# A change to a kernel

A Trainium2 kernel in raw Bass. Each change is traced through the code before it is run; then its result is given, and at the end why.

## The inputs

From the reference program:

~~~python
D_MODEL = 1024
BATCH = 1
SEQ = 1024
DEPTH = 1
DEC_BATCH = 8
DEC_SEQ = 1
PAST_LEN = 8192
PAGE_SIZE = 128
N_META = 16
MIX_WIDTH = D_MODEL
CONV_CH = MIX_WIDTH // 2
CONV_WIDTH = 3
RET_HEADS = 4
QK_DIM = (MIX_WIDTH // 2) // RET_HEADS
V_DIM = (MIX_WIDTH // 2) // RET_HEADS
RET_WIDTH = RET_HEADS * V_DIM
CHUNK = 128
D_FF = 4 * D_MODEL
ROPE_BASE = 10000.0
EPS = 1e-6
IN_WIDTHS = (CONV_CH, CONV_CH, CONV_CH, RET_HEADS * QK_DIM, RET_HEADS * QK_DIM, RET_WIDTH, RET_WIDTH)
IN_TOTAL = sum(IN_WIDTHS)
SPLITS = tuple(int(s) for s in np.cumsum(IN_WIDTHS)[:-1])
kernel_name = "hymba_conv_retention_decode_step"
_drawn_inputs = setup_inputs
def setup_inputs(seed: int = 0) -> dict:
    key = jax.random.key(seed)
    ks = jax.random.split(key, 16)
    f32 = jnp.float32
    return {
        "x_prompt": jax.random.normal(ks[0], (BATCH, SEQ, D_MODEL), f32),
        "x_sample": jax.random.normal(ks[1], (DEC_BATCH, DEC_SEQ, D_MODEL), f32),
        "cache_conv": jax.random.normal(ks[2], (DEPTH, DEC_BATCH, CONV_WIDTH - 1, CONV_CH), f32),
        "state_ret": 0.5 * jax.random.normal(ks[3], (DEPTH, DEC_BATCH, RET_HEADS, QK_DIM, V_DIM), f32),
        "meta_tokens": jax.random.normal(ks[4], (N_META, D_MODEL), f32),
        "norm_mix": 1.0 + 0.02 * jax.random.normal(ks[5], (DEPTH, D_MODEL), f32),
        "w_in": jax.random.normal(ks[6], (DEPTH, D_MODEL, IN_TOTAL), f32) * D_MODEL ** -0.5,
        "conv_w": jax.random.normal(ks[7], (DEPTH, CONV_WIDTH, CONV_CH), f32) * CONV_WIDTH ** -0.5,
        "w_out": jax.random.normal(ks[8], (DEPTH, MIX_WIDTH, D_MODEL), f32) * MIX_WIDTH ** -0.5,
        "norm_mlp": 1.0 + 0.02 * jax.random.normal(ks[9], (DEPTH, D_MODEL), f32),
        "w_up": jax.random.normal(ks[10], (DEPTH, D_MODEL, D_FF), f32) * D_MODEL ** -0.5,
        "w_down": jax.random.normal(ks[11], (DEPTH, D_FF, D_MODEL), f32) * D_FF ** -0.5,
        "norm_final": 1.0 + 0.02 * jax.random.normal(ks[12], (D_MODEL,), f32),
    }
def setup_inputs(seed=0):
    import zlib
    import numpy as np
    out = dict(_drawn_inputs(seed))
    spreads = {}
    factors = {'norm_mlp': 3.573, 'norm_final': 2.859}
    for name, (base, spread) in spreads.items():
        noise = np.random.default_rng([zlib.crc32(name.encode()), seed]).standard_normal(out[name].shape)
        drawn = base * np.exp(spread * noise) if base else spread * noise
        out[name] = __import__('jax').numpy.asarray(drawn.astype(out[name].dtype))
    for name, factor in factors.items():
        out[name] = (out[name] * factor).astype(out[name].dtype)
    return out
~~~

## The kernel

This version passes the check below. Parts that the changes do not touch are left out, as marked.

~~~python
from contextlib import ExitStack
import concourse.bass as bass
import numpy as np
from concourse import mybir
from concourse.alu_op_type import AluOpType as ALU
F32 = mybir.dt.float32
F32R = mybir.dt.float32r
ACT = mybir.ActivationFunctionType
P = 128
D = 1024
META = 16
SEQ = 1024
SAMPLES = 8
# ... lines 14 to 18 left out
KT = D // P
PROMPT = META + SEQ
COLS = PROMPT + SAMPLES
XT = -(-COLS // P)
LAST = COLS - (XT - 1) * P
CHUNKS = XT - 1
SQ = 32
NT = 3
TW = (COLS - META) // NT
START = [META + TW * t for t in range(NT)]
INUNITS = 6
CH = D // 2
# ... lines 31 to 42 left out
TQ = HALF // 2
# ... lines 44 to 48 left out
BANK = (0, 1, 0, 1, 2, 1, 2)
# ... lines 50 to 101 left out
def program(nc, io):
    ctx = ExitStack()
    with ctx:
        place = [16512]
        def at(name, shape, dt, offset):
            return nc.alloc_sbuf_tensor_at(name, [P, *shape], dt, offset=offset)
        def region(size):
            here = place[0]
            place[0] = here + -(-size // 32) * 32
            assert place[0] <= 229344, place[0]
            return here
        def sem(name):
            return ctx.enter_context(nc.semaphore(name))
        W4 = 4 * COLS
# ... lines 116 to 127 left out
        q_rot = at("q_rot", [COLS], F32, o + XT * CH * 4 + W4)
# ... lines 129 to 135 left out
        w = region(4 * 4096)
        w_raw = at("w_raw", [4, 1024], F32, w)
        w2 = region(4 * 4096)
        w_both = at("w_both", [2, 2, 1024], F32R, w2)
        w_hi, w_lo = w_both[:, :, 0, :], w_both[:, :, 1, :]
        rstd_at = region(W4)
        rstd_b = at("rstd_b", [COLS], F32, rstd_at)
        t = region(3 * W4 + XT * P * 4 + 2 * 4096)
        x_raw = at("x_raw", [3, D], F32, t)
        cu = at("cu", [COLS], F32, t)
        u_n = at("u_n", [COLS], F32, t + W4)
        o_tok = at("o_tok", [CHUNKS, P], F32, t + 2 * W4)
        q_dec = at("q_dec", [COLS], F32, t + 2 * W4 + XT * P * 4)
        state = at("state", [SAMPLES, P], F32, t + 3 * W4 + XT * P * 4)
        v_bc = at("v_bc", [SAMPLES, P], F32, t + 3 * W4 + XT * P * 4 + 4096)
        r1, r2 = region(8 * (START[0] + TW)), region(8 * (START[0] + TW))
        rot1 = at("rot1", [2, START[0] + TW], F32, r1)
        rot2 = at("rot2", [2, START[0] + TW], F32, r2)
        prm_raw = at("prm_raw", [P], F32, r2)
        c_rows = at("c_rows", [CH], F32, r1)
        x_blk = [at(f"x_blk{i}", [KT, 4, SQ], F32, t + 3 * W4 + XT * P * 4 + 4096 * i) for i in range(2)]
        k_tok = at("k_tok", [CHUNKS, P], F32, w + 3 * 4096)
        kA_sq = at("kA_sq", [SQ + CH], F32, t + 2 * W4)
        kB_sq = at("kB_sq", [CH], F32, t + 2 * W4 + 4 * (SQ + CH))
        S = at("S", [P], F32, region(512))
        mask = at("mask", [HEADS, P], F32, region(2048))
        dec = at("dec", [HEADS, P], F32, region(2048))
        hsc = at("hsc", [HEADS, 8], F32, region(128))
        ident_at = region(512)
# ... lines 165 to 175 stand in the diff
        s_msk = at("s_msk", [2, P], F32, spare)
        v_tail = at("v_tail", [P], F32, spare + 1024)
        k_meta = at("k_meta", [P], F32, spare + 1536)
        smp = region(128)
        o_smp, sq_smp, std_smp, r_smp = (at(n, [SAMPLES], F32, smp + 32 * i) for i, n in enumerate(("o_smp", "sq_smp", "std_smp", "r_smp")))
# ... lines 181 to 226 left out
        ssq_p, eps_p = small[:, 98:99], small[:, 99:100]
# ... lines 228 to 235 left out
        h_dram = nc.dram_tensor("h_dram", (P, KT, COLS - META), F32, kind="Internal").ap()
        s_dram = nc.dram_tensor("s_dram", (COLS - META,), F32, kind="Internal").ap()
        rx_dram = nc.dram_tensor("rx_dram", (COLS,), F32, kind="Internal").ap()
        r_dram = nc.dram_tensor("r_dram", (COLS - META,), F32, kind="Internal").ap()
        kA_dram = nc.dram_tensor("kA_dram", (P, SQ + CH), F32, kind="Internal").ap()
        kB_dram = nc.dram_tensor("kB_dram", (P, CH), F32, kind="Internal").ap()
        o_dram = nc.dram_tensor("o_dram", (P, CHUNKS * P), F32, kind="Internal").ap()
        m_dram = nc.dram_tensor("m_dram", (UNITS, P, 7, HALF), F32, kind="Internal").ap()
        pair = [ctx.enter_context(nc.psum_tensor(f"pair{i}", [P, 2, 512], F32)) for i in range(4)]
# ... lines 245 to 250 stand in the diff
        ident_in, norm_in, prm_in, tab_in = sem("ident_in"), sem("norm_in"), sem("prm_in"), sem("tab_in")
        vs_out, state_in = sem("vs_out"), sem("state_in")
        sq_moved, kB_moved = sem("sq_moved"), sem("kB_moved")
        state_out, S_out, conv_out = sem("state_out"), sem("S_out"), sem("conv_out")
        y_stored = [sem(f"y_stored{i}") for i in range(4)]
# ... lines 256 to 262 left out
        rot_added, q_ready, u_ready, gate_ready = sem("rot_added"), sem("q_ready"), sem("u_ready"), sem("gate_ready")
        conv_done = sem("conv_done")
        score_done, masked, ktok_ready = sem("score_done"), sem("masked"), sem("ktok_ready")
        turned = sem("turned")
        o_done, o_read, Sinc_done, S_ready = sem("o_done"), sem("o_read"), sem("Sinc_done"), sem("S_ready")
        std_ready, o_normed, yT_done, y_ready = sem("std_ready"), sem("o_normed"), sem("yT_done"), sem("y_ready")
        ksmp_ready, state_dec, state_new = sem("ksmp_ready"), sem("state_dec"), sem("state_new")
        smp_done, smp_read = sem("smp_done"), sem("smp_read")
        silu_done, vtail_ready = sem("silu_done"), sem("vtail_ready")
# ... lines 272 to 667 left out
        def _(act):
# ... lines 669 to 676 left out
            def x_high(i, halves=(0, 1)):
# ... lines 678 to 682 left out
                for hf in halves:
                    act.wait_ge(xT_done, 2 * min(i, BLK[0]) + hf + 1)
                    src = XT_B[i % 2][hf][:, :].rearrange("p (k c) -> p k c", c=P)[:, :, 0:rows_of(i)]
                    if i == XT - 1:
                        s.activation(x_end[:, 4 * hf:4 * hf + 4, 0:LAST], src, ACT.Copy)
                        s.activation(x_end[:, 4 * hf:4 * hf + 4, LAST:32], src[:, :, 0:32 - LAST], ACT.Copy)
                        for c0, c1, r0 in ENDS:
                            ins = s.activation(x_hi[:, 4 * hf:4 * hf + 4, c0:c1], src[:, :, r0:r0 + c1 - c0], ACT.Copy)
                    else:
                        ins = s.activation(x_hi[:, 4 * hf:4 * hf + 4, c0:c1], src, ACT.Copy)
                    ins.then_inc(xhi_done, 1)
            for i in range(XT):
# ... lines 695 to 697 left out
                if i == 0:
                    x_high(0, (0,))
                    act.wait_ge(prm_t, 1)
                    s.activation(prm[:, 0:KT], SMP_B[:, 0:KT], ACT.Copy).then_inc(prm_ready, 1)
                    act.wait_ge(prm_ready, 1)
                    for k in range(KT):
# ... lines 704 to 706 left out
                        s.activation(wv_hi[:, k, :], unit(k // 2, 2)[:, k % 2, :], ACT.Copy, scale=prm[:, GMIX + k:GMIX + k + 1]).then_inc(w_high, 1)
                    act.wait_ge(prm_t, 2)
                    s.activation(prm[:, KT:PROWS], SMP_B[:, KT:PROWS], ACT.Copy).then_inc(prm_ready, 1)
# ... lines 710 to 720 left out
            s.activation(r_rows[0:XT, :], SMP_B[0:XT, 0:P], ACT.Copy).then_inc(prm_ready, 1)
            act.wait_ge(prm_ready, 3)
            act.dma_start(rx_dram[META:PROMPT].rearrange("(c p) -> c p", p=P), r_rows[0:CHUNKS, :]).then_inc(rx_moved, 16)
            for c0, c1, r0 in ENDS:
                act.dma_start(rx_dram[c0:c1].unsqueeze(0), r_rows[CHUNKS:XT, r0:r0 + c1 - c0]).then_inc(rx_moved, 16)
# ... lines 726 to 728 left out
            act.dma_start(rstd_b[:, :], rx_dram[0:COLS].unsqueeze(0).to_broadcast([P, COLS])).then_inc(rx_moved, 16)
            act.wait_ge(main_read, G_IN)
            act.dma_start(io["v_smp"], v[META:LAST, XT - 1, :]).then_inc(vs_out, 16)
            def retention(h, step):
                if step > 0:
                    c = step - 1
                    act.wait_ge(o_done, CHUNKS * h + c + 1)
                    s.activation(o_tok[:, c, :], O_B[:, 0:P], ACT.Copy)
                    s.activation(O_B[:, P:2 * P], O_B[:, 0:P], ACT.Square, accum_out=ms_o[:, c:c + 1]).then_inc(o_read, 1)
                    act.wait_ge(o_read, CHUNKS * h + c + 1)
                if step in (-1, 2):
                    c0, src = (0, kA_sq[:, SQ:SQ + CH]) if step < 0 else (4, kB_sq[:, :])
                    if step < 0:
                        wait_alone(act, sq_moved, MOVED0 + 176 * h + 96)
                        s.activation(k_meta[0:META, :], k_meta[0:META, :], ACT.Copy,
# ... lines 744 to 746 left out
                    s.activation(k_tok[:, c0:c0 + 4, :].rearrange("p c (b s) -> p b c s", s=SQ), src.rearrange("p (b c s) -> p b c s", b=4, s=SQ), ACT.Copy,
                                 scale=hsc[:, bass.ds(h, 1), KDEC:KDEC + 1].rearrange("p a b -> p (a b)")).then_inc(ktok_ready, 1)
            def y_high(parts, l):
                c0, c1 = cols(l)
                for k0, k1 in parts:
                    ins = s.activation(y_hi[:, k0:k1, l, :], y_raw[:, k0:k1, c0:c1], ACT.Copy)
                ins.then_inc(yhi_done, 1)
            def head(h, last):
                for n in range(INUNITS):
                    if n + 1 < INUNITS or not last:
# ... lines 757 to 760 left out
                    for t in range(NT):
# ... lines 762 to 764 left out
                        if j == 4:
                            act.wait_ge(rot_added, 6 * h + 3)
                            s.activation(k_smp, k_rot[:, PROMPT:COLS], ACT.Copy, scale=SCALE).then_inc(ksmp_ready, 1)
                            s.activation(v_tail[0:META, :].unsqueeze(1), v[0:META, XT - 1:XT, bass.ds(h * P, P)], ACT.Copy).then_inc(vtail_ready, 1)
                        if j == 5:
                            wait_alone(act, state_in, 32 * h + 32)
                            s.activation(state[:, :, :], state[:, :, :], ACT.Copy,
                                         scale=hsc[:, bass.ds(h, 1), GAM:GAM + 1].rearrange("p a b -> p (a b)")).then_inc(state_dec, 1)
# ... lines 773 to 789 stand in the diff
                            wait_alone(act, main_read, G_HEAD * h + (G_IN + j + 1))
                            yg = y_raw[:, bass.ds(4 + h, 1), a0:a1]
                            s.activation(yg, yg, ACT.Silu).then_inc(silu_done, 1)
                if last:
                    most, rest = ((0, HEADS - 1), (HEADS, KT)), ((HEADS - 1, HEADS),)
# ... lines 795 to 805 left out
            s.activation(c_rows[0:2 + SAMPLES, :], SMP_B[0:2 + SAMPLES, :], ACT.Copy).then_inc(crows_ready, 1)
            act.wait_ge(crows_ready, 1)
            act.dma_start(io["new_conv_prompt"][0, 0, :, :], c_rows[0:2, :]).then_inc(conv_out, 16)
            act.dma_start(io["new_conv_sample"][0, :, 1, :], c_rows[2:2 + SAMPLES, :]).then_inc(conv_out, 16)
# ... lines 810 to 817 left out
            def first_block(k):
                if k:
                    act.wait_ge(t1_done, k)
                s.activation(b_one[:, :], hid_half(k, 0), ACT.Copy, scale=gain_at(k)).then_inc(one_done, 1)
            def op_split(i, k):
# ... lines 823 to 830 left out
                if i in (1, 4):
                    s.activation(b_hi[i][:, k, :], src, ACT.Copy).then_inc(op_high[i], 1)
                else:
                    s.activation(b_hi[i][:, k, :], src, ACT.Copy, scale=gain_at(n)).then_inc(op_high[i], 1)
            def block_split(i):
# ... lines 836 to 838 left out
                s.activation(b_hi[i][:, :, :], hid[:, n0:n0 + 4, META:META + HALF], ACT.Copy).then_inc(op_high[i], 1)
            def std_rows(t):
# ... lines 841 to 843 left out
                s.activation(std_row[t][0:1, :, :], pair[3][0:1, :, 0:TQ], ACT.Sqrt, scale=1.0 / D, bias=eps[0:1, :]).then_inc(std2_done, 1)
# ... lines 845 to 849 left out
            def up_split(u, i):
# ... lines 851 to 858 left out
                s.activation(up_hi[i][:, :, :], up_source(u, i), ACT.Copy).then_inc(up_high, 1)
# ... lines 860 to 949 left out
            for q, (b, n, ts) in enumerate(DN):
                for i in range(7):
                    if b < BLOCKS - 1 and 7 * n + i in MID_HIGH[b > 0]:
                        mid_split(7 * (b + 1) + MID_HIGH[b > 0][7 * n + i])
                    if b == 0 and i == 0:
                        act.wait_ge(dn_done, 7 * q + 1)
                        s.activation(a1[:, n, :].rearrange("p (t c) -> p t c", c=TQ), pair[BANK[0]][:, :, 0:TQ], ACT.Copy).then_inc(a1_copied, 1)
# ... lines 957 to 986 left out
        def _(dve):
            d = nc.vector
            def low(slot, dst_slot, high_count, lo=w_lo, hi=w_hi):
                dve.wait_ge(w_high, high_count)
                d.tensor_tensor(lo[:, dst_slot, :], w_raw[:, slot, :], hi[:, dst_slot, :], ALU.subtract).then_inc(w_ready, 1)
            dve.sem_inc(y_ready, 2)
            d.memset(eps, EPS).then_inc(const_set, 1)
            d.memset(ones[:, :], 1.0).then_inc(const_set, 1)
            d.memset(rstd_x[:, XT - 1:XT], 0.0).then_inc(const_set, 1)
            def read_v(i):
# ... lines 997 to 1000 left out
                if i == XT - 1:
                    d.tensor_copy(vt[0:rows, :], MAIN[i % 3][32:32 + rows, :]).then_inc(pack_ready, 1)
                    dve.wait_ge(pack_ready, 3)
                    d.tensor_tensor(vt[0:rows, :], src, vt[0:rows, :], ALU.add).then_inc(pack_ready, 1)
                    dve.wait_ge(pack_ready, 4)
                    src = vt[0:rows, :]
                d.tensor_scalar(v[0:rows, i, :], src, rstd_x[0:rows, i:i + 1], None, ALU.mult).then_inc(main_read, 1)
            def row_rms(i):
                rows = rows_of(i)
# ... lines 1010 to 1015 stand in the diff
                    dve.wait_ge(xhi_done, 2 * i + 2)
                    d.tensor_tensor(x_lo[:, :, c0:c1], hid[:, :, c0:c1], x_hi[:, :, c0:c1], ALU.subtract).then_inc(xlo_done, 2)
                    return
                for hf in halves:
                    dve.wait_ge(xhi_done, 2 * i + hf + 1)
                    src = XT_B[i % 2][hf][:, :].rearrange("p (k c) -> p k c", c=P)[:, :, 0:rows_of(i)]
                    if i == XT - 1:
                        d.tensor_tensor(x_end[:, 4 * hf:4 * hf + 4, 32:32 + LAST], src, x_end[:, 4 * hf:4 * hf + 4, 0:LAST], ALU.subtract).then_inc(pack_ready, 1)
                        for c0, c1, r0 in ENDS:
                            ins = d.tensor_tensor(x_lo[:, 4 * hf:4 * hf + 4, c0:c1], src[:, :, r0:r0 + c1 - c0], x_hi[:, 4 * hf:4 * hf + 4, c0:c1], ALU.subtract)
                    else:
                        ins = d.tensor_tensor(x_lo[:, 4 * hf:4 * hf + 4, c0:c1], src, x_hi[:, 4 * hf:4 * hf + 4, c0:c1], ALU.subtract)
                    ins.then_inc(xlo_done, 1)
# ... lines 1029 to 1032 left out
            for i in range(XT):
                if i > 1:
                    x_low(i)
                if i == 0:
                    x_low(0, (0,))
                    for k in range(KT):
# ... lines 1039 to 1041 left out
                        d.scalar_tensor_tensor(out=wv_lo[:, k, :], in0=unit(k // 2, 2)[:, k % 2, :], scalar=prm[:, GMIX + k:GMIX + k + 1],
                                               in1=wv_hi[:, k, :], op0=ALU.mult, op1=ALU.subtract).then_inc(w_ready, 1)
# ... lines 1044 to 1047 left out
                    row_rms(i - 1)
                if i + 1 in BLK:
                    x_turn(i + 1)
            row_rms(XT - 1)
            read_v(XT - 2)
# ... lines 1053 to 1059 stand in the diff
                    dve.wait_ge(S_out, 16 * h + 16)
                    d.tensor_copy(S[:, :], S_B[:, 0:P]).then_inc(S_ready, 1)
                elif step > 0:
                    dve.wait_ge(Sinc_done, 9 * h + step + 1)
                    dve.wait_ge(S_ready, 9 * h + step)
                    d.scalar_tensor_tensor(out=S[:, :], in0=S[:, :], scalar=hsc[:, bass.ds(h, 1), GAMP:GAMP + 1].rearrange("p a b -> p (a b)"),
                                           in1=S_B[:, 0:P], op0=ALU.mult, op1=ALU.add).then_inc(S_ready, 1)
                if 0 <= step < CHUNKS:
                    dve.wait_ge(score_done, CHUNKS * h + step + 1)
                    d.tensor_tensor(s_msk[:, step % 2, :].unsqueeze(1), SC_B[:, 0:P].unsqueeze(1), mask[:, bass.ds(h, 1), :], ALU.mult).then_inc(masked, 1)
            def y_low(parts, l, count):
                c0, c1 = cols(l)
                dve.wait_ge(yhi_done, count)
                for k0, k1 in parts:
                    d.tensor_tensor(y_lo[:, k0:k1, c0:c1], y_raw[:, k0:k1, c0:c1], y_hi[:, k0:k1, l, :], ALU.subtract).then_inc(ylo_done, 1)
            def head(h, last):
                own = [0]
                def mine(ins):
                    own[0] += 1
                    ins.then_inc(dve_own, 1)
                    dve.wait_ge(dve_own, OWN * h + own[0])
                most, rest = ((0, HEADS - 1), (HEADS, KT)), ((HEADS - 1, HEADS),)
                for n in range(INUNITS):
                    for t in range(NT):
# ... lines 1084 to 1091 left out
                        if j == 13:
                            dve.wait_ge(std_ready, h + 1)
                            mine(d.reciprocal(rstd_o[:, 0:CHUNKS], std_o[:, 0:CHUNKS]))
                            d.tensor_tensor(o_tok[:, :, :], o_tok[:, :, :], rstd_o[:, 0:CHUNKS].unsqueeze(2).to_broadcast([P, CHUNKS, P]), ALU.mult).then_inc(o_normed, 1)
                            if not last:
# ... lines 1097 to 1109 stand in the diff
                                d.tensor_tensor(yr, yb.unsqueeze(1), yr, ALU.mult).then_inc(y_ready, 1)
                        if last and j == 17:
                            y_low(most, 0, 1)
                            y_low(rest, 0, 2)
                        dve.wait_ge(main_done, G_HEAD * h + (G_IN + j + 1))
                        if n < 2:
                            sl = j % 2
                            if j >= 2:
                                dve.wait_ge(rot_added, 6 * h + (j - 1))
                            d.tensor_tensor(rot1[:, sl, 0:w], pb[:, 0:w], cosr[:, a0:a1], ALU.mult)
                            d.tensor_tensor(rot2[0:64, sl, 0:w], pb[64:128, 0:w], sinr[64:128, a0:a1], ALU.mult)
                            d.tensor_tensor(rot2[64:128, sl, 0:w], pb[0:64, 0:w], sinr[0:64, a0:a1], ALU.mult).then_inc(main_read, 1)
# ... lines 1122 to 1125 left out
                            if j == 4:
                                d.transpose(kB_sq[:, :].rearrange("p (j c s) -> p c j s", j=4, s=SQ),
                                            k_rot[:, META + CH:PROMPT].rearrange("p (c j s) -> p c j s", j=4, s=SQ)).then_inc(turned, 1)
                        elif n == 2:
                            d.tensor_tensor(u_n[:, a0:a1], pb[:, 0:w], rstd_b[:, a0:a1], ALU.mult).then_inc(main_read, 1)
                        elif n == 3:
                            dve.wait_ge(u_ready, 3 * h + t + 1)
                            d.tensor_tensor(cu[:, a0:a1], pb[:, 0:w], u_n[:, a0:a1], ALU.mult).then_inc(main_read, 1)
                        elif n == 4:
                            d.tensor_tensor(y_raw[:, bass.ds(4 + h, 1), a0:a1], pb[:, 0:TW].unsqueeze(1), rstd_b[:, a0:a1].unsqueeze(1), ALU.mult).then_inc(main_read, 1)
                        else:
                            if t == 0:
                                dve.wait_ge(gate_ready, h + 1)
                            yb = y_raw[:, bass.ds(h, 1), a0:a1]
                            d.tensor_tensor(yb, pb[:, 0:TW].unsqueeze(1), yb, ALU.mult).then_inc(main_read, 1)
                        if chunk_step(2 * j + 1) is not None:
# ... lines 1142 to 1154 stand in the diff
                            def cache(r):
                                rows_ = prm[:, CACHE:PROWS].rearrange("p (b r c) -> p r c b", b=SAMPLES, r=2)
                                return rows_[:, r, bass.ds(h, 1), :]
                            dve.wait_ge(main_read, G_HEAD * h + (G_IN + j + 1))
                            yp = y_raw[:, bass.ds(h, 1), META:PROMPT]
                            ys = y_raw[:, bass.ds(h, 1), PROMPT:COLS]
                            def cucols(c0, c1):
                                return cu[:, c0:c1].unsqueeze(1)
                            d.tensor_scalar(yp, cucols(META - 2, PROMPT - 2), cw(0), None, ALU.mult)
                            mine(d.tensor_scalar(ys, cache(0), cw(0), None, ALU.mult))
                            d.scalar_tensor_tensor(out=yp, in0=cucols(META - 1, PROMPT - 1), scalar=cw(1), in1=yp, op0=ALU.mult, op1=ALU.add)
                            mine(d.scalar_tensor_tensor(out=ys, in0=cache(1), scalar=cw(1), in1=ys, op0=ALU.mult, op1=ALU.add))
                            d.tensor_copy(c_tail[:, bass.ds(h, 1), :], cucols(PROMPT - 2, COLS)).then_inc(ctail_done, 1)
                            d.scalar_tensor_tensor(out=yp, in0=cucols(META, PROMPT), scalar=cw(2), in1=yp, op0=ALU.mult, op1=ALU.add)
                            d.scalar_tensor_tensor(out=ys, in0=cucols(PROMPT, COLS), scalar=cw(2), in1=ys, op0=ALU.mult, op1=ALU.add).then_inc(conv_done, 1)
                if not last:
                    wait_alone(dve, sq_moved, MOVED0 + 176 * h + 176)
                    yr = y_raw[:, bass.ds(4 + h, 1), META:PROMPT].rearrange("p o (c b s) -> p (o c) b s", b=4, s=SQ)
                    d.tensor_tensor(yr, cu[:, 0:CHUNKS * P].rearrange("p (b c s) -> p c b s", b=4, s=SQ), yr, ALU.mult).then_inc(y_ready, 2)
                if last:
                    y_low(most, 1, 3)
                    y_low(rest, 1, 4)
                assert own[0] == OWN
# ... lines 1178 to 1182 left out
            def out_read(j):
# ... lines 1184 to 1187 left out
                d.tensor_tensor(hc, bank[j % 6][:, 0:TW], hc, ALU.add).then_inc(h_done, 1)
            def square_sum(gi):
# ... lines 1190 to 1193 left out
                d.tensor_tensor(ssq_h[:, l, :], ssq_h[:, l, :], h_sq[:, :], ALU.add).then_inc(ssq_done, 1)
            def combine(j, k):
                h11, h12, h21, h22 = hid_half(k, 0), hid_half(k, 1), hid_half(k + 4, 0), hid_half(k + 4, 1)
                if j == 1:
# ... lines 1198 to 1200 left out
                    d.scalar_tensor_tensor(out=h12, in0=h12, scalar=gain_at(k), in1=b_one[:, :], op0=ALU.mult, op1=ALU.subtract).then_inc(t1_done, 1)
                elif j == 2:
# ... lines 1203 to 1205 left out
                    d.scalar_tensor_tensor(out=h12, in0=h22, scalar=gain_at(k + 4), in1=h12, op0=ALU.mult, op1=ALU.subtract).then_inc(t2_done, 1)
                elif j == 3:
                    dve.wait_ge(t2_done, k + 1)
                    dve.wait_ge(one_done, k + 1)
                    d.scalar_tensor_tensor(out=h11, in0=h11, scalar=gain_at(k), in1=h12, op0=ALU.mult, op1=ALU.subtract).then_inc(t3_done, 1)
                else:
# ... lines 1212 to 1215 left out
                    d.scalar_tensor_tensor(out=h21, in0=h21, scalar=gain_at(k + 4), in1=h12, op0=ALU.mult, op1=ALU.subtract).then_inc(t4_done, 1)
            def op_rest(i, k):
# ... lines 1218 to 1220 left out
                if i in (1, 4):
                    if i == 4:
                        dve.wait_ge(conv_out, 48)
                    d.tensor_tensor(b_lo[i][:, k, :], src, b_hi[i][:, k, :], ALU.subtract).then_inc(op_low[i], 1)
                else:
                    d.scalar_tensor_tensor(out=b_lo[i][:, k, :], in0=src, scalar=gain_at(n), in1=b_hi[i][:, k, :], op0=ALU.mult, op1=ALU.subtract).then_inc(op_low[i], 1)
            def block_rest(i):
                dve.wait_ge(op_high[i], 1)
                n0 = 0 if i == 3 else 4
                d.tensor_tensor(b_lo[i][:, :, :], hid[:, n0:n0 + 4, META:META + HALF], b_hi[i][:, :, :], ALU.subtract).then_inc(op_low[i], 1)
# ... lines 1231 to 1375 left out
            def final_norm(i, part=None):
# ... lines 1377 to 1389 left out
                elif part < 2:
                    f0, f1 = CH * part, CH * part + CH
                    ins = d.scalar_tensor_tensor(out=y_out[i % 4][0:rows, f0:f1], in0=final_bank(i)[0:rows, part, :], scalar=rstd_f[0:rows, j:j + 1],
# ... lines 1393 to 1453 left out
        def _(pe):
            m_ = nc.tensor
            def three(out, pairs, waits=None, middle=None):
                for i, (sh, sl, mh, ml) in enumerate(pairs):
# ... lines 1458 to 1461 left out
                    ins = m_.matmul(out, sl, mh, start=False, stop=i == len(pairs) - 1)
# ... lines 1463 to 1465 left out
            def transposes(i, ks=range(KT)):
# ... lines 1467 to 1471 left out
                for k in ks:
# ... lines 1473 to 1476 left out
                    ins = m_.transpose(XT_B[i % 2][k // 4][:, P * (k % 4):P * (k % 4) + rows], x_raw[0:rows, i % 3, P * k:P * k + P], ident[0:rows, 0:rows])
                    if k % 4 == 3:
                        ins.then_inc(xT_done, 1)
            def v_rows(i):
# ... lines 1481 to 1485 left out
                if i == XT - 1:
# ... lines 1487 to 1489 left out
                    for k in range(KT):
                        ins = m_.matmul(MAIN[i % 3][0:LAST, :], x_end[:, k, 0:LAST], wv_lo[:, k, :], start=False, stop=k == KT - 1, skip_group_check=True)
                    ins.then_inc(main_done, 1)
                    return
                out = MAIN[i % 3][:, :]
                if i == 0:
                    for k in range(KT):
                        if k == 1:
                            transposes(0, range(4, KT))
                        if k == KT - 2:
                            pe.wait_ge(prm_in, 48)
                            m_.transpose(SMP_B[:, 0:PROWS], prm_raw[0:PROWS, :], ident[0:PROWS, 0:PROWS]).then_inc(prm_t, 1)
# ... lines 1502 to 1510 left out
                else:
                    for k in range(KT):
                        m_.matmul(out, x_hi[:, k, c0:c1], wv_hi[:, k, :], start=k == 0, stop=False)
                        m_.matmul(out, x_lo[:, k, c0:c1], wv_hi[:, k, :], start=False, stop=False)
                        if k < KT - 1:
                            m_.matmul(out, x_hi[:, k, c0:c1], wv_lo[:, k, :], start=False, stop=False)
                m_.matmul(out, x_hi[:, KT - 1, c0:c1], wv_lo[:, KT - 1, :], start=False, stop=True).then_inc(main_done, 1)
            def keep_warm(n):
                for _ in range(n):
                    m_.matmul(MAIN[2][:, 0:P], ones[:, :], ones[:, :], start=True, stop=True)
# ... lines 1521 to 1525 left out
            m_.transpose(SMP_B[:, 0:KT], prm_raw[0:KT, :], ident[0:KT, 0:KT]).then_inc(prm_t, 1)
            keep_warm(WARM[1])
            for i in range(XT):
# ... lines 1529 to 1531 left out
                if i == XT - 2:
                    pe.wait_ge(rstdx_done, XT)
                    m_.transpose(SMP_B[0:XT, 0:P], rstd_x, ident[:, :]).then_inc(prm_t, 1)
# ... lines 1535 to 1537 left out
            def retention(h, step):
                if step == 0:
                    pe.wait_ge(ktok_ready, 2 * h + 1)
                    wait_alone(pe, vtail_ready, h + 1)
                    m_.matmul(S_B[:, 0:P], k_meta[0:META, :], v_tail[0:META, :], start=True, stop=True).then_inc(Sinc_done, 1)
                elif step > 0:
# ... lines 1544 to 1550 stand in the diff
                    m_.matmul(O_B[:, 0:P], s_msk[:, c % 2, :], vc, start=True, stop=False)
                    m_.matmul(O_B[:, 0:P], q_dec[:, c0:c0 + P], S[:, :], start=False, stop=True).then_inc(o_done, 1)
                    if c == 4:
                        wait_alone(pe, ktok_ready, 2 * h + 2)
                    m_.matmul(S_B[:, 0:P], k_tok[:, c, :], vc, start=True, stop=True).then_inc(Sinc_done, 1)
                if 0 <= step < CHUNKS:
# ... lines 1557 to 1560 left out
                    m_.matmul(SC_B[:, 0:P], k_rot[:, c0:c0 + P], q_dec[:, c0:c0 + P], start=True, stop=True).then_inc(score_done, 1)
            def head(h, last):
                for n in range(INUNITS):
                    pe.wait_ge(w_ready, INUNITS * h + (U_IN + n + 1))
                    for t in range(NT):
                        j = NT * n + t
                        a0, a1 = unit_cols(n, t)
                        pe.wait_ge(main_read, G_HEAD * h + (G_IN + j - 2))
                        middle = None
# ... lines 1570 to 1587 stand in the diff
                                ins = m_.transpose((SC_B, KT_B)[c // 4][:, P * (c % 4):P * (c % 4) + P], o_tok[:, c, :], ident[:, :])
                                if c % 4 == 3:
                                    ins.then_inc(yT_done, 1)
            with pe.Fori(0, HEADS - 1) as h:
                head(h, False)
            head(HEADS - 1, True)
            pe.wait_ge(ctail_done, HEADS)
            pe.wait_ge(smp_read, 2 * HEADS)
            for h in range(HEADS):
                ins = m_.transpose(SMP_B[0:2 + SAMPLES, P * h:P * h + P], c_tail[:, h, :], ident[:, :])
            ins.then_inc(ctailT_done, 1)
            def out_tile(j):
# ... lines 1600 to 1604 left out
                elif j == 3:
                    pe.wait_ge(o_read, CHUNKS * HEADS)
# ... lines 1607 to 1611 left out
                for idx, k in enumerate(K_ORDER):
# ... lines 1613 to 1616 left out
                    m_.matmul(to, sh, mh, start=idx == 0, stop=False)
                    m_.matmul(to, sh, ml, start=False, stop=False)
                    ins = m_.matmul(to, sl, mh, start=False, stop=idx == KT - 1)
                ins.then_inc(main_done, 1)
            def row_sums(t):
# ... lines 1622 to 1625 left out
                for l in range(2):
                    ins = m_.matmul(pair[3][:, l, 0:TQ], ones[:, :], ssq_h[:, l, TQ * t:TQ * t + TQ], start=True, stop=True)
                ins.then_inc(sum_done, 1)
            for j in range(TILES):
                out_tile(j)
            def product(to, shs, sls, mhs, mls, i):
                last = len(mhs) - 1
                more = not STARTS[i]
                for k in range(len(mhs)):
                    m_.matmul(to, shs[k], mhs[k], start=STARTS[i] and k == 0, stop=False, skip_group_check=more)
                    m_.matmul(to, shs[k], mls[k], start=False, stop=False, skip_group_check=more)
                    ins = m_.matmul(to, sls[k], mhs[k], start=False, stop=k == last, skip_group_check=more)
                return ins
            for q in range(UNITS):
                for i in range(7):
# ... lines 1641 to 1662 left out
                    for t in range(2):
                        ins = product(pair[BANK[i]][:, t, 0:TQ], [up_hi[i][:, k, :] for k in range(4)], [up_lo[i][:, k, :] for k in range(4)],
# ... lines 1665 to 1668 left out
            def final_transposes(i, fs=range(KT), early=False):
# ... lines 1670 to 1684 left out
                for f in fs:
                    src = rest_f[:, f, :] if l is None else acc(f % 4, 2 * (f // 4) + l)[:, c0:c1]
                    ins = m_.transpose(final_bank(i)[0:final_rows(i), f // 4, P * (f % 4):P * (f % 4) + P], src, ident[:, :])
                ins.then_inc(fT_done, 1)
            for q, (b, n, ts) in enumerate(DN):
                wi = q if q < NW else q - 3
                for i in range(7):
# ... lines 1692 to 1708 left out
                    for t in ts:
                        c0, c1 = dn_cols(ts) if len(ts) == 1 else (TQ * t, TQ * t + TQ)
                        ins = product(half_bank(i)[:, 0:c1 - c0] if len(ts) == 1 else pair[BANK[i]][:, t, 0:TQ], [dn_hi[wn][i][:, k, :] for k in range(2)], [dn_lo[wn][i][:, k, :] for k in range(2)],
# ... lines 1712 to 1773 left out
~~~

## The check

Each version is built for the chip and then run in the instruction-level simulator with its race detector on. The run must end, and the outputs must be finite and agree with the reference within bounds. A version can fail by a data race, a semaphore race, a deadlock, NaN or inf, wrong values, a read of memory that it has not written, or a refusal by the build. The simulator fills memory that was never written with NaN and refuses most reads of bytes that still belong to an earlier tile.

## Change 1, to the kernel above

~~~diff
--- before.py
+++ after.py
@@ -165,11 +165,17 @@
         ident = at("ident", [P], F32, ident_at)
         ones = at("ones", [P], F32, region(512))
         prm = at("prm", [PROWS], F32, region(4 * PROWS))
-        small = at("small", [104], F32, region(416))
+        small_at = region(416)
+        small = at("small", [104], F32, small_at)
         eps = small[:, 0:1]
         ssq_x, std_x, rstd_x = small[:, 1:10], small[:, 10:19], small[:, 19:28]
         ms_o, std_o, rstd_o = small[:, 28:38], small[:, 38:48], small[:, 48:58]
         k_smp = small[:, 58:66]
+        fold = small[0:2 * SAMPLES, 88:88 + SAMPLES]
+        q_ext = at("q_ext", [2 * SAMPLES], F32R, small_at + 4 * 72)
+        s_hi = at("s_hi", [SAMPLES, P], F32R, r1)
+        o_ext = at("o_ext", [P], F32, r1 + 4096)
+        s_lo = at("s_lo", [SAMPLES, P], F32R, t + 3 * W4 + XT * P * 4 + 4096)
         ssq_f, std_f, rstd_f = small[:, 96:98], small[:, 100:102], small[:, 102:104]
         c_tail = at("c_tail", [HEADS, 2 + SAMPLES], F32, region(160))
         spare = region(2048)
@@ -245,6 +251,7 @@
         bank = [pair[i // 2][:, i % 2, :] for i in range(8)]
         MAIN = bank[0:3]
         O_B, SC_B, KT_B, S_B, SMP_B = bank[3:8]
+        QS_B = pair[2]
         XT_B = [(bank[3], bank[4]), (bank[5], bank[6])]
         x_in, x_half, wv_first = [sem(f"x_in{i}") for i in range(3)], sem("x_half"), sem("wv_first")
         raw_in = [sem(f"raw_in{i}") for i in range(4)]
@@ -773,17 +780,20 @@
                         if chunk_step(2 * j + 1) is not None:
                             retention(h, chunk_step(2 * j + 1))
                         if j == 11:
-                            act.wait_ge(state_new, h + 1)
+                            act.wait_ge(state_new, 2 * h + 1)
                             act.dma_start(io["new_ret_sample"][0, :, bass.ds(h, 1), :, :].rearrange("b h d e -> d (b h) e"), state[:, :, :]).then_inc(state_out, 16)
-                        if j == 12:
-                            act.wait_ge(smp_done, 2 * h + 1)
+                            act.wait_ge(rot_added, 6 * h + 6)
+                            s.activation(s_hi[:, :, :], state[:, :, :], ACT.Copy).then_inc(state_dec, 1)
+                        if j == 15:
+                            act.wait_ge(smp_done, 3 * h + 2)
                             s.activation(o_smp[:, :], SMP_B[:, 0:SAMPLES], ACT.Copy)
                             s.activation(sq_smp[:, :], SMP_B[:, 0:SAMPLES], ACT.Square).then_inc(smp_read, 1)
+                        if j == 12:
                             s.activation(std_o[:, 0:CHUNKS], ms_o[:, 0:CHUNKS], ACT.Sqrt, scale=1.0 / DK, bias=eps).then_inc(std_ready, 1)
                             act.wait_ge(S_ready, 9 * h + 9)
                             act.dma_start(io["new_ret_prompt"][0, 0, bass.ds(h, 1), :, :].rearrange("h d e -> (h d) e"), S[:, :]).then_inc(S_out, 16)
-                        if j == 13:
-                            act.wait_ge(smp_done, 2 * h + 2)
+                        if j == 16:
+                            act.wait_ge(smp_done, 3 * h + 3)
                             s.activation(std_smp[:, :], SMP_B[:, SAMPLES:2 * SAMPLES], ACT.Sqrt, scale=1.0 / DK, bias=eps).then_inc(smp_read, 1)
                         if n == 4:
                             a0, a1 = narrow(t)
@@ -1010,6 +1020,7 @@
                 dve.wait_ge(stdx_done, i + 1)
                 d.reciprocal(rstd_x[0:rows, i:i + 1], std_x[0:rows, i:i + 1]).then_inc(rstdx_done, 1)
             dve.wait_ge(ident_in, 16)
+            d.tensor_tensor(fold, ident[0:2 * SAMPLES, 0:SAMPLES], ident[0:2 * SAMPLES, SAMPLES:2 * SAMPLES], ALU.add)
             def x_low(i, halves=(0, 1)):
                 c0, c1 = tok(i)
                 if i in BLK:
@@ -1053,7 +1064,7 @@
             low(0, 0, U_IN + 1)
             read_v(XT - 1)
             dve.wait_ge(rope_ready, 1)
-            OWN = 5
+            OWN = 5 + 1 + 7
             def retention(h, step):
                 if step == 0:
                     dve.wait_ge(Sinc_done, 9 * h + 1)
@@ -1097,13 +1108,25 @@
                                 dve.wait_ge(o_normed, h + 1)
                                 d.transpose(u_n[:, 0:CHUNKS * P].rearrange("p (j c s) -> p c j s", j=4, s=SQ),
                                             o_tok[:, :, :].rearrange("p c (j s) -> p c j s", s=SQ)).then_inc(turned, 1)
-                        if j == 15:
+                        if j == 14:
+                            dve.wait_ge(smp_done, 3 * h + 1)
+                            for b in range(SAMPLES):
+                                part = QS_B[0:2 * SAMPLES, b // 4, P * (b % 4):P * (b % 4) + P]
+                                if b == 0:
+                                    mine(d.tensor_scalar(o_ext[0:2 * SAMPLES, :], part, fold[:, b:b + 1], None, ALU.mult))
+                                else:
+                                    ins = d.scalar_tensor_tensor(out=o_ext[0:2 * SAMPLES, :], in0=part, scalar=fold[:, b:b + 1], in1=o_ext[0:2 * SAMPLES, :], op0=ALU.mult, op1=ALU.add)
+                                    if b < SAMPLES - 1:
+                                        mine(ins)
+                            ins.then_inc(masked, 1)
+                        if j == 16:
                             dve.wait_ge(smp_read, 2 * h + 2)
                             mine(d.reciprocal(r_smp[:, :], std_smp[:, :]))
                             mine(d.tensor_tensor(o_smp[:, :], o_smp[:, :], r_smp[:, :], ALU.mult))
                             dve.wait_ge(silu_done, 3 * h + 3)
                             ys = y_raw[:, bass.ds(4 + h, 1), PROMPT:COLS]
                             d.tensor_tensor(ys, o_smp[:, :].unsqueeze(1), ys, ALU.mult)
+                        if j == 15:
                             for i, yb in enumerate((SC_B, KT_B) if last else ()):
                                 dve.wait_ge(yT_done, i + 1)
                                 yr = y_raw[:, bass.ds(4 + h, 1), META + CH * i:META + CH * i + CH]
@@ -1142,13 +1165,20 @@
                             retention(h, chunk_step(2 * j + 1))
                         if 7 <= j < 11:
                             if j == 7:
-                                dve.wait_ge(state_dec, h + 1)
+                                dve.wait_ge(state_dec, 2 * h + 1)
                                 dve.wait_ge(state_in, 32 * h + 32)
                                 dve.wait_ge(ksmp_ready, h + 1)
                             for b in (2 * j - 14, 2 * j - 13):
                                 last_b = d.scalar_tensor_tensor(out=state[:, b, :], in0=v_bc[:, b, :], scalar=k_smp[:, b:b + 1], in1=state[:, b, :], op0=ALU.mult, op1=ALU.add)
                             if j == 10:
                                 last_b.then_inc(state_new, 1)
+                        if j == 12:
+                            dve.wait_ge(rot_added, 6 * h + 6)
+                            qs = q_rot[:, PROMPT:COLS]
+                            mine(d.tensor_copy(q_ext[:, 0:SAMPLES], qs))
+                            d.tensor_tensor(q_ext[:, SAMPLES:2 * SAMPLES], qs, q_ext[:, 0:SAMPLES], ALU.subtract)
+                            dve.wait_ge(state_dec, 2 * h + 2)
+                            d.tensor_tensor(s_lo[:, :, :], state[:, :, :], s_hi[:, :, :], ALU.subtract).then_inc(state_new, 1)
                         if j == 11:
                             def cw(r):
                                 return prm[:, bass.ds(h + (CW + 4 * r), 1)]
@@ -1544,7 +1574,7 @@
                     c = step - 1
                     c0 = META + P * c
                     vc = v[:, c, bass.ds(h * P, P)]
-                    pe.wait_ge(masked, CHUNKS * h + c + 1)
+                    pe.wait_ge(masked, 9 * h + c + 1)
                     pe.wait_ge(S_ready, 9 * h + c + 1)
                     if c:
                         pe.wait_ge(o_read, CHUNKS * h + c)
@@ -1570,18 +1600,25 @@
                         if chunk_step(2 * j) is not None:
                             def middle():
                                 retention(h, chunk_step(2 * j))
+                        if j == 13:
+                            def middle():
+                                pe.wait_ge(state_new, 2 * h + 2)
+                                for hb in range(2):
+                                    m_.matmul(QS_B[0:2 * SAMPLES, hb, :], q_ext[:, :], s_hi[:, 4 * hb:4 * hb + 4, :].rearrange("p b e -> p (b e)"),
+                                              start=True, stop=False, skip_group_check=True)
+                                    ins = m_.matmul(QS_B[0:SAMPLES, hb, :], q_ext[:, 0:SAMPLES], s_lo[:, 4 * hb:4 * hb + 4, :].rearrange("p b e -> p (b e)"),
+                                                    start=False, stop=True, skip_group_check=True)
+                                ins.then_inc(smp_done, 1)
+                        if j == 15:
+                            def middle():
+                                pe.wait_ge(smp_read, 2 * h + 1)
+                                m_.matmul(SMP_B[:, SAMPLES:2 * SAMPLES], ones[:, :], sq_smp[:, :], start=True, stop=True).then_inc(smp_done, 1)
                         three(MAIN[t][:, 0:a1 - a0], w_pairs(n % 2, x_hi, x_lo, a0, a1), middle=middle).then_inc(main_done, 1)
                         if chunk_step(2 * j + 1) is not None:
                             retention(h, chunk_step(2 * j + 1))
-                        if j == 12:
-                            pe.wait_ge(state_new, h + 1)
-                            pe.wait_ge(rot_added, 6 * h + 6)
-                            for b in range(SAMPLES):
-                                ins = m_.matmul(SMP_B[:, b:b + 1], state[:, b, :], q_rot[:, PROMPT + b:PROMPT + b + 1], start=True, stop=True)
-                            ins.then_inc(smp_done, 1)
-                        if j == 13:
-                            pe.wait_ge(smp_read, 2 * h + 1)
-                            m_.matmul(SMP_B[:, SAMPLES:2 * SAMPLES], ones[:, :], sq_smp[:, :], start=True, stop=True).then_inc(smp_done, 1)
+                        if j == 14:
+                            pe.wait_ge(masked, 9 * h + 9)
+                            m_.matmul(SMP_B[:, 0:SAMPLES], o_ext[0:2 * SAMPLES, :], fold, start=True, stop=True).then_inc(smp_done, 1)
                         if j == 14 and last:
                             pe.wait_ge(o_normed, h + 1)
                             for c in range(CHUNKS):
~~~

### Trace

1. The diff, in order.
 - SBUF names: `small_at`; `fold` is `small` columns 88:96 on 16 partitions; `q_ext` lies over columns 72:88; `s_hi` at `r1`; `o_ext` at `r1 + 4096`; `s_lo` at the address of `v_bc`.
 - PSUM: `QS_B = pair[2]`, which is banks 4 and 5, also `SC_B` and `KT_B`.
 - ACT: `state_new` waits become 2h+1, a new `s_hi` copy increments `state_dec`, and the `SMP_B` reads move to j = 15 and 16.
 - DVE: `fold` is built after `ident_in`; OWN becomes 13; a new j = 14 block increments `masked`; the sample normalisation moves to j = 16; `state_dec` becomes 2h+1; a new j = 12 block splits q and the state.
 - PE: `masked` becomes 9h+c+1; middles are added at j = 13 and 15; a fold matmul follows j = 14; the eight per-sample matmuls go.

2. Sizes. COLS = 16 + 1024 + 8 = 1048, XT = 9, CHUNKS = 8, TW = 344. Each of `r1` and `r2` is 8·360 = 2880 bytes, already a multiple of 32, so they adjoin and give 5760 bytes. `s_hi` takes 0..4096 and `o_ext` takes 4096..4608: inside. `s_lo` takes 4096 bytes, exactly the size of `v_bc`. `q_ext` is 16 floats at byte 288, columns 72..88, below `fold` at 88..96 and `ssq_f` at 96. `k_smp` ends at 66. No region grows. Lines 181 to 226 are left out, so whether another name uses columns 72..96 is not shown.

3. Do the products give the old result? `q_ext[d, r]` holds the high part for r < 8 and the rest for r ≥ 8. The first matmul gives QS[r, (b,e)] over 16 rows and 512 columns, one bank per `hb`. The second adds q-high times `s_lo` on rows 0..7. Only low times low is lost. `fold[r, b]` is ident[r, b] + ident[r, 8+b], so it is 1 at r = b and r = b+8. The DVE sum over b keeps QS[r, r mod 8, :]. The last matmul, `o_ext` as lhsT and `fold` as rhs, yields [e, b] in `SMP_B[:, 0:8]`, the shape and meaning of the old result.

4. Accumulation bits. The first matmul of each bank has `start=True`; the second writes rows 0..7 of the same quadrant and columns. The Trainium skill's PSUM page says a start clears the bank on the quadrants written and a later plain write adds where the bit is set. Bits are set by the first matmul, so the second adds. The two banks are separate zero regions.

5. Does anything still live in banks 4 and 5 when PE writes QS at j = 13? ACT at j = 12 waits `S_ready, 9 * h + 9` and takes `std_o` of all eight `ms_o` columns, so retention ends by then, and the j = 13 middle displaces no retention step. For chunk 7 PE itself waited `masked` 9h+8, which DVE raises after reading `SC_B`. The printed head lines use `KT_B` only in the last head, after j = 14. The write is ordered.

6. QS read at j = 14. DVE waits `smp_done, 3 * h + 1`, raised by the last QS matmul; PE instructions complete in order, so both banks are done. Each op has one PSUM input, the others are SBUF, all starting at partition 0. The o_ext chain needs a wait per link: b = 0 and b = 1..6 go through `mine`, b = 7 raises `masked` to 9h+9. PE waits 9h+9 before the fold matmul, and, in the last head, before the transposes into `SC_B` and `KT_B`. In the next head the score matmul follows that same PE wait.

7. Count of `mine`: j = 11 two, j = 12 one, j = 13 one, j = 14 seven, j = 16 two: 13. OWN = 5+1+7 = 13, so `assert own[0] == OWN` holds.

8. Semaphores by number, h = 0, 1, 3. `masked`: eight from retention plus one; PE waits 1..8, 10..17, 28..35 and then 9, 18, 36. `smp_done`: three per head; waits 3h+1 (DVE), 3h+2 and 3h+3 (ACT). `state_dec`: j = 5 and j = 11, waits 2h+1 and 2h+2. `state_new`: j = 10 and j = 12, waits 2h+1 (ACT) and 2h+2 (PE). `smp_read` stays at two per head, so `smp_read, 2 * HEADS` is still right. Each semaphore is raised by one engine.

9. Could the new order lock? DVE j = 12 waits ACT j = 11, which waits `state_new` 2h+1 from DVE j = 10 and `rot_added` 6h+6 from units ending at j = 5. PE j = 13 waits DVE j = 12, whose `main_done` comes from PE j = 12. DVE j = 14 waits PE j = 13. PE after j = 14 has already issued the j = 14 product, then waits DVE's j = 14 block, which stands ahead of the j = 14 `main_done` wait. ACT j = 15 waits that fold matmul; PE's j = 15 middle waits ACT j = 15; ACT j = 16 waits PE j = 15; DVE j = 16 waits ACT j = 16. Each points backwards. No cycle in printed lines.

10. `s_hi` and `o_ext` lie over `rot1` and `rot2`. Both ACT (j = 11) and DVE (j = 12) wait `rot_added` 6h+6, so the rotations have been consumed. In head h+1, DVE writes rot1 at j = 0: PE's reads of `s_hi` ended at `smp_done` 3h+1, and its read of `o_ext` precedes `smp_read` 2h+2, both waited by DVE. `c_rows` in the same bytes is written by ACT after `smp_done` 3h+3. Ordered.

11. `fold` and `q_ext` on DVE. `fold` has no increment, but later DVE ops with `mine` complete behind it on the in-order queue, and PE takes it after `masked`. The copy of q-high is under `mine` before the subtraction reads it. The q-low write carries no increment, yet `state_new` 2h+2 comes from a later DVE op. PE's earlier read of `q_ext` ended before `smp_done` 3h+1.

12. `ys` moves from before the last head's `y_ready` to after it. Does ACT then read stale sample columns in `y_high(most, 1)`? The DVE counts fix ACT's order: most 0, rest 0, most 1, rest 1. Rest 0 needs columns up to the middle, which DVE writes at j = 16 (t = 1 spans 360..704). That product's `main_read` follows `ys` on DVE. ACT's own lines 795 to 805 are left out, but rest 0 cannot be correct without that wait, so most 1 falls after `ys`. In the other heads `y_ready` comes at the end.

13. `std_o` at j = 12 loses the `smp_done` wait in front of it. Its old reader, DVE's j = 13 reciprocal, precedes the `main_read` that ACT waits for in the `n == 4` lines of the previous head; `ms_o` is covered by the `o_read` waits in retention.

14. `s_lo` replaces `v_bc` after its last read at j = 10, and the state is read by DVE at j = 12. The reload for head h+1 is in left-out lines. It must not start at `state_new` h+1 or at an old `smp_done` count. In the old version it had to follow PE's reads of `state`; the count kept at two per head, `smp_read`, would serve and now comes after all new reads. The page does not show which is used.

15. Weighing. Every printed count, address and order closes. The riskiest new access is `s_lo` in the bytes of `v_bc`, where the printed end is `smp_done` 3h+1 seen by DVE; the reload's own wait is unseen. Next is QS in the score bank, closed by `masked` 9h+9. The forecast is a pass, with a data race on that reload as the main alternative.

Verdict before the run: it passes the check (chance of passing: 75 in 100).

### Result

The version failed with a data race.

~~~text
RaceCondition: Single-core race (core 0)
READ(y_raw_53) without proper synchronization with prior op WRITE(y_raw_53) which is Activation instruction #200, but this READ is only synchronized with Activation instructions through #198.
Prior Instruction I-3018 : ACT Activation out=[dt.float32@y_raw_53_set+7352:[[8384, 128], [1, 344]]] in=[dt.float32@y_raw_53_set+7352:[[8384, 128], [1, 344]], 0, 1, 0] func=ActivationFunctionType.Silu  update:S[silu_done]++1
Current Instruction I-5284 : DVE TensorTensor wait:S[yT_done]>=1 out=[dt.float32@y_raw_53_set+7352:[[8384, 128], [1, 512]]] in=[dt.float32@pair2_set:[[1024, 128], [1, 512]], dt.float32@y_raw_53_set+7352:[[8384, 128], [1, 512]]] op=AluOpType.mult  update:S[y_ready]++1
~~~

## Trying a fix

The message names a DVE read at byte-row element 7352 of `y_raw`, which is 7·1048 + 16: row 4 + h for h = 3, from column META. It is the last head's `yr` product at j = 15, waiting only `yT_done` 1. The prior write is ACT's `Silu` on the same row, 344 columns, so t = 0 at j = 12. The two `yr` products together need all three Silu units. The old j = 15 block waited `silu_done, 3 * h + 3` for `ys`, and that wait also covered `yr`. The change moved it to j = 16, behind `yr`; step 12 followed only `ys`. A repair can put the wait before `yr`. Moving it to the start of j = 15 covers `ys` too, and the other heads' closing product still follows it.

~~~diff
--- before.py
+++ after.py
@@ -1124,8 +1124,8 @@
                             mine(d.reciprocal(r_smp[:, :], std_smp[:, :]))
                             mine(d.tensor_tensor(o_smp[:, :], o_smp[:, :], r_smp[:, :], ALU.mult))
-                            dve.wait_ge(silu_done, 3 * h + 3)
                             ys = y_raw[:, bass.ds(4 + h, 1), PROMPT:COLS]
                             d.tensor_tensor(ys, o_smp[:, :].unsqueeze(1), ys, ALU.mult)
                         if j == 15:
+                            dve.wait_ge(silu_done, 3 * h + 3)
                             for i, yb in enumerate((SC_B, KT_B) if last else ()):
                                 dve.wait_ge(yT_done, i + 1)
~~~

The count 3h+3 takes in the Silu units of j = 12, 13 and 14. ACT's last one needs `main_read` from DVE's j = 14, which precedes the new wait, and ACT's j = 15 wait comes after it, so no cycle arises. No count or address changes. What remains is a fault hidden behind this one: the order of `ys` before the final `y_high`, or a left-out reload. Both look ordered, so a pass is likely. Chance of passing: 83 in 100.

The patched version passed the check.

The run confirms that moving the wait ahead of the loop cures the race, and that the `ys` order and the left-out reload, doubted beforehand, raise nothing in this check; the patched version was not run on a chip. In heads 0 to 2, no printed line at j = 15 needs the wait; there it is for `ys` at j = 16 and the closing product. "byte-row element 7352" counts elements: the row pitch is 8384 = 8·1048.

## Why change 1 failed

The deciding rule is from the Trainium skill's overview: engines run in parallel and synchronise only through semaphores. Before the change, one DVE wait at j = 15, ahead of both `ys` and the loop, ordered ACT's in-place `s.activation(yg, yg, ACT.Silu)` before both. PE's `yT_done` gives no such order. A chip is exposed to multiplying a gate before Silu; how often is not run.

The trace in hindsight. The fault sits in a place that no step visited. Step 1 records that "the sample normalisation moves to j = 16", but no step names `silu_done` among the waits that moved with it; step 9 has only the `smp_read` one ("DVE j = 16 waits ACT j = 16"). Step 12 never asks what the j = 15 loop left behind still waits for. Step 13 makes exactly that check for the `smp_done` wait lost before `std_o`, but not for `silu_done`.

The hunk shows `silu_done` standing above the inserted `if j == 15:`, and the loop below it with `yT_done` alone. Tracing `yT_done` back through PE reaches DVE's `o_normed` and `masked`, and no printed wait there on this head's Silu by ACT.

Step 15's "Every printed count, address and order closes" is false. Its alternative, a race on the `v_bc` reload, was not reported. The patched version leaves that reload unchanged, and the check accepted it; its wait is among lines left out.

To carry over. When a change splits a block or moves part of it later, list every wait inside the old block and, for each statement that stays at the earlier place, check that the producer it relied on is still ordered before it, by a wait at or before that place or through a chain of waits, including under a flag such as `last`.
